# A change to a kernel

A Trainium2 kernel in raw Bass. Each change is traced through the code before it is run; then its result is given, and at the end why.

## The inputs

From the reference program:

~~~python
D_MODEL = 1024
BATCH = 1
SEQ = 512
DEPTH = 1
D_MIX = D_MODEL
DA_HEADS = 4
DA_HEAD_DIM = 64
DA_VAL_DIM = 2 * DA_HEAD_DIM
DA_QK = DA_HEADS * 2 * DA_HEAD_DIM
DA_WIDTH = DA_HEADS * DA_VAL_DIM
ML_HEADS = 4
ML_HEAD_DIM = (D_MIX - DA_WIDTH) // ML_HEADS
ML_WIDTH = ML_HEADS * ML_HEAD_DIM
ML_CONV = 4
ML_CHUNK = 64
IN_SPLITS = (DA_QK, DA_QK, DA_WIDTH, ML_WIDTH, ML_WIDTH, ML_WIDTH, ML_WIDTH, ML_HEADS, ML_HEADS)
N_IN = sum(IN_SPLITS)
MEM_LEN = 256
X_HEADS = 4
X_HEAD_DIM = D_MODEL // X_HEADS
N_GROUPS = 4
EXPERTS_PER_GROUP = 8
N_EXPERTS = N_GROUPS * EXPERTS_PER_GROUP
TOP_K = 2
D_EXPERT = 512
MOE_BLOCK = 128
Q_BLOCK = 128
ROPE_THETA = 10000.0
EPS = 1e-6
DEPTH_2 = 2
D_CONV = 512
CONV_WIDTH = 31
N_HEADS = 8
D_HEAD_OUT = 64
D_ATTN = N_HEADS * D_HEAD_OUT
D_MIX_2 = D_CONV + D_ATTN
Q_LORA = 256
KV_LORA = 128
N_IDX_HEADS = 8
D_IDX = 64
TOPK_MAX = 256
N_BUCKETS = 32
MAX_DISTANCE = 128
D_IN_PROJ = sum(SPLIT_SIZES)
_drawn_inputs = setup_inputs
def setup_inputs(seed=0):
    out = dict(first_inputs(seed))
    for name, value in second_inputs(seed + 1).items():
        if name != "x":
            out[name + "_2"] = value
    return out
def setup_inputs(seed=0):
    import zlib
    import numpy as np
    out = dict(_drawn_inputs(seed))
    spreads = {}
    factors = {'ml_conv_b': 3.072,
     'ml_norm_g': 3.132,
     'norm_x_g': 4.985,
     'norm_mem_g': 5.74,
     'b_router_group': 11.576,
     'b_router_expert': 5.286,
     'conv_b_2': 3.305,
     'conv_ln_b_2': 4.816,
     'q_norm_g_2': 3.356}
    for name, (base, spread) in spreads.items():
        noise = np.random.default_rng([zlib.crc32(name.encode()), seed]).standard_normal(out[name].shape)
        drawn = base * np.exp(spread * noise) if base else spread * noise
        out[name] = jnp.asarray(drawn.astype(out[name].dtype))
    for name, factor in factors.items():
        out[name] = (out[name] * factor).astype(out[name].dtype)
    return out
~~~

## The kernel

This version passes the check below. Parts that the changes do not touch are left out, as marked.

~~~python
import math
from contextlib import ExitStack
import numpy as np
import concourse.bass as bass
from concourse import mybir
F32 = mybir.dt.float32
U32 = mybir.dt.uint32
ALU = mybir.AluOpType
ACT = mybir.ActivationFunctionType
AX = mybir.AxisListType
T = 512
D = 1024
EPS = 1e-6
BIG = -1.0e30
TAKEN = -3.0e38
SLOTS = 5
NE = 32
CAP = 512
BLK = 64
# ... lines 20 to 22 left out
    at, n = {}, 0
    for name, w in fields:
        at[name] = (n, w)
# ... lines 26 to 45 left out
        self.at = {}
        self.plan = None
    def step(self, *name):
        self.value += self.by
        if name:
            assert name not in self.at, name
            self.at[name] = self.value
        return self.sem, self.by
    def done(self, *name):
        return self.sem, (1 if self.plan is None else self.plan[name])
    def last(self):
        return self.sem, self.value
    def again(self):
        self.plan, self.at, self.value = self.at, {}, 0
# ... lines 60 to 63 left out
    def wait_ge(self, sem, value):
        if self.seen.get(sem.name, 0) < value:
            self.seen[sem.name] = value
            self.e.wait_ge(sem, value)
# ... lines 68 to 81 left out
    def take(self, pe, count, *name, among=range(8)):
        turn = self.turn.get(among, 0)
        self.turn[among] = turn + 1
        i = among[turn % len(among)]
        if self.full[i] is not None:
            c, n = self.full[i]
            pe.wait_ge(*c.done(*n))
        self.full[i] = (count, name)
        self.of[name] = i
        return self.views[i]
    def at(self, *name):
        return self.views[self.of[name]]
# ... lines 94 to 114 left out
    def at(self, name, *shape):
        return self.views[self.slot[name]](*shape)
    def landed(self, name):
        return self.counts[self.slot[name]].done(*name)
# ... lines 119 to 124 left out
def product(pe, o, pairs, first=True, last=True):
    for j, (l, r) in enumerate(pairs):
        i = pe.e.matmul(o, l, r, start=first and j == 0, stop=last and j == len(pairs) - 1)
    return i
def build(nc, a, out):
    with ExitStack() as ctx:
        k = Kernel()
        k.nc, k.a, k.out = nc, a, out
        arena = ctx.enter_context(nc.sbuf_tensor("arena", [128, NFREE], F32))
        def view(at, *shape):
            n = 1
            for s in shape:
                n *= s
            assert at + n <= NFREE, (at, shape)
            v = arena[:, at:at + n]
            if len(shape) == 2:
                v = v.rearrange("p (a b) -> p a b", a=shape[0])
            elif len(shape) == 3:
                v = v.rearrange("p (a b c) -> p a b c", a=shape[0], b=shape[1])
            return v
        counts = []
        def count(name, by=1):
# ... lines 147 to 149 left out
        k.view = view
# ... lines 151 to 153 left out
        k.u_d = nc.dram_tensor("bias_rows", [8, 384], F32).ap()
# ... lines 155 to 158 left out
        k.tab, k.scat, k.fh_in, k.ki_in = (count(n, 16) for n in ("tab", "scat", "fh_in", "ki_in"))
# ... lines 160 to 163 left out
        k.over = {n: ctx.enter_context(nc.semaphore("over_" + n))
                  for n in ("idx", "gather", "w1", "w3", "w2", "pe", "act", "dve", "y")}
        k.banks = Banks([ctx.enter_context(nc.psum_tensor(f"bank{i}", [128, 512], F32))[:, :] for i in range(8)])
        k.ring = Ring([lambda *s, at=i * 4096: view(at, *s) for i in range(SLOTS)],
                      [count(f"ring{i}", 16) for i in range(SLOTS)])
# ... lines 169 to 172 left out
        def C(name, lo=0, hi=None):
            at, w = C_AT[name]
            return cst[:, at + lo:at + (w if hi is None else hi)]
        def P(name, lo=0, hi=None):
            at, w = P_AT[name]
            return prm[:, at + lo:at + (w if hi is None else hi)]
        k.C, k.P = C, P
        k.ident = C("ident")
# ... lines 181 to 184 left out
        k.HT = view(ht_at, 8, 512)
        k.MOD = view(ht_at + 4096, 4, 8)
        k.CACT = view(ht_at + 4128, 8)
        base = ht_at + 4136
        used = [NFREE - 600]
        def small(n):
            at = used[0]
            used[0] += n
            return view(at, n)
# ... lines 194 to 213 left out
def memory(k, view, small, base, ht_at):
# ... lines 215 to 264 left out
    at = [base]
# ... lines 266 to 281 left out
    k.xt = [next_(8, BLK) for j in range(2)]
# ... lines 283 to 285 left out
    at[0] = base + 9216
# ... lines 287 to 303 left out
    k.CS, k.RK = next_(5, 32), next_(4, 32)
    k.Y01 = [view(moe_at + j * 4096, 4, 1024) for j in range(2)]
# ... lines 306 to 319 stand in the diff
    k.KVT = view(q + 1536, 4, 128)
    k.KI = view(q + 2048, 512)
    k.csq = view(q + 2048, 512)
    k.WI = view(q + 2560, 4, 8)
    k.MADD = view(q + 2592, 4, 512)
# ... lines 325 to 331 stand in the diff
    k.tmp.append(view(q + 8888, 512))
    k.junk2 = view(q + 6688, 1024)
# ... lines 334 to 338 left out
    k.var = small(4)
# ... lines 340 to 355 left out
    P, R = k.pe, k.ring
# ... lines 357 to 387 left out
def pe_features(k, pe, tag, xn, nt, among=range(8)):
# ... lines 389 to 396 left out
def pe_mod(k, pe, l, part):
# ... lines 398 to 400 left out
    for c in range(8):
        i = product(pe, b[:, c:c + 1], [(acc[:, c, :], k.C("ones", 0, 1))])
    i.then_inc(*k.pe.step("mod", l, part))
def pe_gate(k, pe, l, n):
# ... lines 405 to 412 stand in the diff
    product(pe, b, [(k.HT[:, c, t * 128:(t + 1) * 128], w[:, c, :]) for c in range(8)]).then_inc(*k.pe.step(*name))
def pe_mixer_in(k, pe):
    P, A, V, B, R = k.pe, k.act, k.dve, k.banks, k.ring
    pe.wait_ge(*A.done("hT", "mix", 6))
    pe.wait_ge(*V.done("hT", "mix", 7))
# ... lines 418 to 447 left out
def pe_diff_attention(k, pe):
    P, A, V, B = k.pe, k.act, k.dve, k.banks
# ... lines 450 to 452 left out
    for tick in range(2 * 15 + 7):
        for s, phase in live(tick, 16, 2, 6):
            h, t = divmod(s, 4)
            nk = (t + 1) * 128
# ... lines 457 to 474 left out
    P, A, V, B = k.pe, k.act, k.dve, k.banks
    b = B.take(pe, V, "gs")
    pe.wait_ge(*A.done("g3"))
    for j, src in ((0, k.gp[3]), (1, k.gp[5])):
# ... lines 479 to 483 left out
    for tick in range(2 * 3 + 3):
# ... lines 485 to 502 left out
    P, A, V, B, R = k.pe, k.act, k.dve, k.banks, k.ring
# ... lines 504 to 522 left out
    B, R = k.banks, k.ring
# ... lines 524 to 532 left out
    P, A, V, B, R = k.pe, k.act, k.dve, k.banks, k.ring
# ... lines 534 to 544 left out
    for tick in range(7 + 6):
# ... lines 546 to 574 left out
def pe_router(k, pe):
    P, A, V, B, R = k.pe, k.act, k.dve, k.banks, k.ring
# ... lines 577 to 593 left out
    for j, m in enumerate((0, 64)):
        b = B.take(pe, V, "lt", j)
        pe.wait_ge(*A.done("lg"))
# ... lines 597 to 602 stand in the diff
    product(pe, b[:, 0:128], [(k.C("ones"), flat)])
    product(pe, b[:, 128:256], [(k.C("before"), flat)]).then_inc(*P.step("cnt"))
# ... lines 605 to 607 left out
    pe.e.transpose(b[:, 32:64], k.TR[0:32, :], k.ident[0:32, 0:32]).then_inc(*P.step("idx"))
def pe_expert_up(k, pe, e):
    P, V, B, R = k.pe, k.dve, k.banks, k.ring
# ... lines 611 to 627 left out
    P, A, V, B, R = k.pe, k.act, k.dve, k.banks, k.ring
# ... lines 629 to 665 left out
def act_features(k, act, tag, nt, dst, scale, bias=None):
    for f in range(0, 8, 2):
        act.wait_ge(*k.pe.done("hT", tag, f))
        act.e.activation(dst[:, f, 0:nt * 128], k.banks.at("hT", tag, f)[:, 0:nt * 128], ACT.Identity,
                         scale=scale[:, f:f + 1],
# ... lines 671 to 675 left out
    P, A, V, B = k.pe, k.act, k.dve, k.banks
# ... lines 677 to 699 left out
    act.e.activation(g0, g0, ACT.Exp, scale=-1.0).then_inc(*A.step())
    act.wait_ge(*A.last())
    act.e.activation(g0, g0, ACT.Ln, bias=1.0).then_inc(*A.step("softplus"))
    act.wait_ge(*V.done("g3"))
    act.e.activation(g3, g3, ACT.Exp, scale=-1.0).then_inc(*A.step("g3"))
def act_diff_attention(k, act):
    P, A, V, B = k.pe, k.act, k.dve, k.banks
    for tick in range(2 * 15 + 5):
# ... lines 708 to 722 left out
def act_mlstm(k, act):
    P, A, V, B = k.pe, k.act, k.dve, k.banks
    act.wait_ge(*V.done("gs"))
    for tick in range(2 * 3 + 2):
        for h, phase in live(tick, 4, 2, 1):
# ... lines 728 to 730 left out
            else:
                act.wait_ge(*V.done("nbm", h))
                for s in range(4):
                    lo = s * 128
                    bias = k.GS[:, s * 4 + h:s * 4 + h + 1]
# ... lines 736 to 739 left out
                    act.e.activation(k.wt[s][:, lo:lo + 128], NBM[:, lo:lo + 128], ACT.Exp,
                                     bias=bias).then_inc(*A.step("wt", h, s))
def act_mem(k, act):
    P, A, B = k.pe, k.act, k.banks
# ... lines 744 to 760 left out
def act_cross(k, act):
    P, A, V, B = k.pe, k.act, k.dve, k.banks
# ... lines 763 to 770 left out
    for tick in range(7 + 6):
        for s, phase in live(tick, 8, 1, 5):
            h, v = divmod(s, 2)
            xs = k.XS[:, s % 8, :]
            if phase == 0:
                act.wait_ge(*V.done("xs", s))
                for u in range(2):
                    if s >= 4:
                        act.wait_ge(*P.done("xt", s - 4))
                    i = act.e.activation(k.px[(2 * s + u) % 8], B.at("xs", s)[:, 256 * u:256 * u + 256], ACT.Exp,
                                         bias=xs[:, u:u + 1], accum_out=xs[:, 2 + u:3 + u])
                i.then_inc(*A.step("xs", s))
            elif phase == 3:
                if h >= 2:
                    act.wait_ge(*P.done("xv", h - 2, 1))
                act_copy(k, act, k.PX[h % 2][:, :, v * 256:v * 256 + 256], B.at("xt", s).rearrange("p (m q) -> p m q", m=2),
                         "xt", s)
            elif phase == 5 and v == 1:
# ... lines 789 to 794 stand in the diff
            act_row_store(k, act, t - 1)
# ... lines 796 to 799 left out
def act_router(k, act):
    P, A, V, B = k.pe, k.act, k.dve, k.banks
    act.wait_ge(*V.done("tab"))
    act.e.dma_start(k.tab_d.rearrange("(p c) o -> p (c o)", p=128), k.TAB).then_inc(*k.tab.step("clear"))
    for f in range(1, 8, 2):
        act_copy(k, act, k.HT[:, f, :], B.at("hT", "f", f), "hT", "f", f)
# ... lines 806 to 811 stand in the diff
    act.e.activation(k.ex, k.ex, ACT.Exp).then_inc(*A.step("ex"))
    act.wait_ge(*k.scat.done(7))
    act.e.dma_start(k.TR[0:32, :].bitcast(U32), k.tab_d[0:NE * CAP, :].rearrange(
        "(e s) o -> e (s o)", e=NE)[:, 0:128]).then_inc(*k.tab.step("slots"))
def act_first(k, act):
    P, A, V, a = k.pe, k.act, k.dve, k.a
# ... lines 818 to 845 left out
def dve_features(k, dve, tag, nt, dst, scale, bias=None):
# ... lines 847 to 868 left out
def dve_mod(k, dve, l, part):
    V = k.dve
# ... lines 871 to 874 left out
    else:
# ... lines 876 to 879 left out
        dve.e.tensor_tensor(dst, dst, k.P(f"gpre{l}"), ALU.mult).then_inc(*V.step("scale", l))
def dve_next_mod(k, dve, i):
# ... lines 882 to 884 left out
    if i < 8:
        l, part, n = MODS[i]
# ... lines 887 to 892 stand in the diff
        dve.wait_ge(*P.done("swap", g))
        dve.e.tensor_tensor(tmp, B.at("swap", g), C("sin"), ALU.mult).then_inc(*V.step("swap", g))
        dve.e.tensor_tensor(raw, raw, C("cos"), ALU.mult).then_inc(*V.step())
        dve.wait_ge(*V.last())
        dve.e.tensor_tensor((k.QT if g < 4 else k.KT)[:, g % 4, :], raw, tmp, ALU.add).then_inc(*V.step("rot", g))
# ... lines 898 to 954 left out
def dve_diff_attention(k, dve):
    P, A, V, B, C = k.pe, k.act, k.dve, k.banks, k.C
    for tick in range(2 * 15 + 7):
# ... lines 958 to 965 left out
                    dve.e.tensor_tensor(b[:, nk - 128:nk], b[:, nk - 128:nk], C("causal"), ALU.add).then_inc(*V.step("dac", s, m))
# ... lines 967 to 988 left out
    P, A, V, B, C = k.pe, k.act, k.dve, k.banks, k.C
    dve_copy(k, dve, k.GS, B.at("gs")[:, 0:32], "gs")
    em = k.GS[:, 16:32].rearrange("p (t h) -> p t h", t=4)
    for tick in range(2 * 3 + 3):
# ... lines 993 to 1022 left out
    P, A, V, G, B = k.pe, k.act, k.dve, k.pool, k.banks
# ... lines 1024 to 1030 left out
    P, A, V, G = k.pe, k.act, k.dve, k.pool
# ... lines 1032 to 1069 left out
    P, V, B = k.pe, k.dve, k.banks
# ... lines 1071 to 1088 left out
    V = k.dve
# ... lines 1090 to 1095 left out
    P, A, V, B = k.pe, k.act, k.dve, k.banks
# ... lines 1097 to 1103 left out
    for tick in range(7 + 6):
# ... lines 1105 to 1127 left out
    P, A, V, B, C = k.pe, k.act, k.dve, k.banks, k.C
# ... lines 1129 to 1224 left out
    P, A, V, B = k.pe, k.act, k.dve, k.banks
# ... lines 1226 to 1234 left out
    P, V, B = k.pe, k.dve, k.banks
# ... lines 1236 to 1240 left out
    P, A, V, G = k.pe, k.act, k.dve, k.pool
# ... lines 1242 to 1261 left out
    pool.e.tensor_tensor(ss, ss, k.C("half").broadcast_to([128, ss.shape[1]]), ALU.pow).then_inc(*k.pool.step("root", *name))
# ... lines 1263 to 1281 left out
    P, A, V = k.pe, k.act, k.dve
# ... lines 1283 to 1314 left out
    P, A, V, B, C, o = k.pe, k.act, k.dve, k.banks, k.C, k.over
# ... lines 1316 to 1320 left out
    xg, xt, hs, ht, yb = k.xg[0][0:BLK, :], k.xt[0], k.hs[0][0:BLK, :], k.ht[0], k.yb[0]
# ... lines 1322 to 1396 left out
def sp_second(k, sp):
    P, A, V, R = k.pe, k.act, k.dve, k.ring
# ... lines 1399 to 1406 left out
    for l in range(2):
        w_in = rows(k.a[f"w2_in{l}"], 8, 2504)
        def cols(name, lo, hi, end):
# ... lines 1410 to 1418 left out
        k.QQ[l] = R.at(("qq", l), 8, 512)
# ... lines 1420 to 1425 left out
    sp.wait_ge(*V.done("x2", 1, 3))
    sp.e.dma_start(k.out.rearrange("(t p) d -> p t d", p=128), k.X).then_inc(*k.o_out.step("out"))
# ... lines 1428 to 1442 stand in the diff
        b = B.take(pe, k.dve if j else k.act, "hT", l, t, j, among=among)
        for f in range(4):
            i = pe.e.transpose(b[:, f * 128:(f + 1) * 128], xn[:, 4 * j + f, :], k.ident)
# ... lines 1446 to 1452 stand in the diff
    product(pe, b[:, 0:456], [(k.HT[:, c, t * 128:(t + 1) * 128], w[:, c, :]) for c in range(8)]).then_inc(*k.pe.step("c", l, t))
def pe_index_scores(k, pe, l, t):
# ... lines 1455 to 1461 stand in the diff
    B, R = k.banks, k.ring
    b = B.take(pe, k.act, "o2", l, t, n, among=among) if half else B.at("o2", l, t, n)
    w = R.at((f"w2_out{l}", half), 4, 1024)
    pe.wait_ge(*R.landed((f"w2_out{l}", half)))
    i = product(pe, b, [(k.YT2[:, 4 * half + c, t * 128:(t + 1) * 128], w[:, c, n * 512:(n + 1) * 512]) for c in range(4)],
                bool(half), not half)
    i.then_inc(*(k.pe.step("o2 attention", l, t, n) if half else k.pe.step("o2", l, t, n)))
def pe_attend(k, pe, l):
    P, A, V, B, R = k.pe, k.act, k.dve, k.banks, k.ring
    w_uv = R.at(("w_uv", l), 8, 64)
    for tick in range(TICKS):
        for s, phase in live(tick, len(ATTEND), 2, 8):
            t, h0, g = ATTEND[s]
            nk = (t + 1) * 128
            q = slice(t * 128, (t + 1) * 128)
            half = h0 // 4
# ... lines 1478 to 1498 left out
            elif phase == 8 and (h0 + g) % 4 == 0:
# ... lines 1500 to 1507 left out
                i.then_inc(*P.step("uv", l, t, half))
        if tick in GC_AT:
            pe.wait_ge(*R.landed(("gc", l)))
            f = GC_AT[tick]
# ... lines 1512 to 1517 stand in the diff
def pe_layer(k, pe, l):
    P, A, V, B, R = k.pe, k.act, k.dve, k.banks, k.ring
# ... lines 1520 to 1539 stand in the diff
    pe.wait_ge(*V.done("cT", l, 1))
# ... lines 1541 to 1551 stand in the diff
        pe_by_feature(k, pe, ("ga2", l, f), A, R.at(("ga", l), 8, 512), f, k.HT)
    w = R.at(("w_uq", l), 2, 1024)
    pe.wait_ge(*R.landed(("w_uq", l)))
    for h in range(8):
# ... lines 1556 to 1579 stand in the diff
    for f in range(4):
        b = B.take(pe, V, "pw", l, f, among=(4, 5))
        product(pe, b, [(w[:, c, f * 128:(f + 1) * 128], k.YC[:, c, :]) for c in range(4)]).then_inc(*P.step("pw", l, f))
    pe.wait_ge(*V.done("uv", l, 3, 1))
# ... lines 1584 to 1586 left out
    for t in range(4):
        for n in range(2):
            pe_out_part(k, pe, l, t, n, 0, None)
# ... lines 1590 to 1602 stand in the diff
    scale, shift, b = k.MOD[:, 2 * l + 1, :], k.MOD[:, 2 * l, :], k.banks.at("hT", l, t, 0)
    act.wait_ge(*k.pe.done("hT", l, t, 0))
    for f in range(4):
        i = act.e.activation(k.HT[:, f, t * 128:(t + 1) * 128], b[:, f * 128:(f + 1) * 128], ACT.Identity,
                             scale=scale[:, f:f + 1], bias=shift[:, f:f + 1])
    i.then_inc(*k.act.step("hT", l, t, 0))
def act_c(k, act, l, t):
    A, b = k.act, k.banks.at("c", l, t)
    act.wait_ge(*k.pe.done("c", l, t))
    if t:
        act.wait_ge(*A.done("csq", l, t - 1))
    act.e.activation(k.csq[:, 0:256], b[:, 0:256], ACT.Square, scale=1.0 / 16, accum_out=k.c_ss[t][:, 0:1])
    act.e.activation(k.csq[:, 256:384], b[:, 256:384], ACT.Square, scale=128 ** -0.5,
                     accum_out=k.c_ss[t][:, 1:2]).then_inc(*A.step("csq", l, t))
def act_glu(k, act, l, f):
    act.wait_ge(*k.pe.done("g", l, f))
    if f:
        act.wait_ge(*k.dve.done("u", l, f - 1))
    act.e.activation(k.tmp[0], k.banks.at("g", l, f), ACT.Sigmoid).then_inc(*k.act.step("g", l, f))
R_TILES = (1, 2, 3, 8)
def act_index_scores(k, act, l, t):
    nk = (t + 1) * 128
# ... lines 1625 to 1631 left out
def act_attend(k, act, l):
    P, A, V, B = k.pe, k.act, k.dve, k.banks
    for tick in range(TICKS):
        for s, phase in live(tick, len(ATTEND), 2, 6):
            t, h0, g = ATTEND[s]
            nk = (t + 1) * 128
            ds, E, half = k.DS[:, s % 8, :], k.tmp[s % 4], h0 // 4
            if phase == 1:
                act.wait_ge(*V.done("as", l, s))
                for j in range(g):
                    e = E[:, j * nk:(j + 1) * nk]
                    i = act.e.activation(e, e, ACT.Exp, scale=-1.0 if g == 1 else 1.0, bias=ds[:, j:j + 1],
# ... lines 1644 to 1718 stand in the diff
                n = phase // 2
                act.wait_ge(*V.done("first", t, n))
                act.wait_ge(*A.last())
                act.e.activation(k.junky, k.X[:, t, :], ACT.Square,
                                 accum_out=k.y_ss[:, n, t:t + 1]).then_inc(*A.step("sq", "first", n, t))
    for l in range(2):
        act_layer(k, act, l)
def dve_ht(k, dve, l, t):
    scale, shift, b = k.MOD[:, 2 * l + 1, :], k.MOD[:, 2 * l, :], k.banks.at("hT", l, t, 1)
    dve.wait_ge(*k.pe.done("hT", l, t, 1))
    for f in range(4):
        i = dve.e.tensor_scalar(k.HT[:, 4 + f, t * 128:(t + 1) * 128], b[:, f * 128:(f + 1) * 128],
                                scale[:, 4 + f:5 + f], shift[:, 4 + f:5 + f], ALU.mult, ALU.add)
    i.then_inc(*k.dve.step("hT", l, t, 1))
def dve_c_raw(k, dve, l, t):
    ss, b = k.c_ss[t], k.banks.at("c", l, t)
    dve.wait_ge(*k.act.done("csq", l, t))
    dve.e.tensor_scalar(ss, ss, 1.0, EPS, ALU.mult, ALU.add).then_inc(*k.dve.step("ms", "c", l, t))
    dve.e.tensor_copy(k.KIT[:, t, :].rearrange("p (a d) -> p a d", a=2),
                      b[:, 384:448].unsqueeze(1).broadcast_to([128, 2, 64]))
    dve.e.tensor_scalar(k.WI[:, t, :], b[:, 448:456], 512 ** -0.5, None, ALU.mult).then_inc(*k.dve.step())
def dve_c(k, dve, l, t):
    ss, b = k.c_ss[t], k.banks.at("c", l, t)
    dve.wait_ge(*k.pool.done("root", "c", l, t))
    dve.e.tensor_scalar(k.KVT[:, t, :], b[:, 256:384], ss[:, 1:2], None, ALU.mult)
    dve.e.tensor_scalar(k.CQT[:, t, :], b[:, 0:256], ss[:, 0:1], None, ALU.mult).then_inc(*k.dve.step("c", l, t))
def dve_glu(k, dve, l, f):
    dve.wait_ge(*k.act.done("g", l, f))
# ... lines 1747 to 1753 stand in the diff
            dve.e.tensor_scalar(yc, x, cw, k.P(f"convb{l}", f, f + 1), ALU.mult, ALU.add).then_inc(*V.step("tap", l, f, j))
        else:
            dve.wait_ge(*V.done("tap", l, f, j - 1))
            dve.e.scalar_tensor_tensor(out=yc, in0=x, scalar=cw, in1=yc, op0=ALU.mult, op1=ALU.add).then_inc(
                *V.step("tap", l, f, j))
def dve_index_scores(k, dve, l, t):
    V = k.dve
    nk = (t + 1) * 128
    S = k.MADD[:, t, 0:nk]
    for h in range(8):
        n = 8 * (3 - t) + h
        r, w = k.tmp[R_TILES[n % 4]][:, 0:nk], k.WI[:, t, h:h + 1]
        dve.wait_ge(*k.act.done("is", l, t, h))
        if h == 0:
            dve.e.tensor_scalar(S, r, w, None, ALU.mult).then_inc(*V.step("is", l, n))
# ... lines 1769 to 1786 stand in the diff
        for s, phase in live(tick, len(ATTEND), 2, 8):
            t, h0, g = ATTEND[s]
            nk = (t + 1) * 128
            w = min(nk, 256)
            ds, E, half = k.DS[:, s % 8, :], k.tmp[s % 4], h0 // 4
# ... lines 1792 to 1821 left out
            elif phase == 8 and (h0 + g) % 4 == 0:
                ga = k.GA[:, 2 * half:2 * half + 2, t * 128:(t + 1) * 128]
# ... lines 1824 to 1857 stand in the diff
            ins = dve.e.tensor_scalar(dst, B.at("cT", l, i), k.P(f"qg{l}", 1, 2), None, ALU.mult)
        else:
# ... lines 1860 to 1887 stand in the diff
        dve.e.tensor_tensor(k.GC[:, f, :], k.GC[:, f, :], B.at("pw", l, f), ALU.mult).then_inc(*V.step("pw", l, f))
    for t in range(4):
        ss, yv, x = k.ps[t][:, 4 * l:4 * l + 1], k.YV[t % 2], k.X[:, t, :]
        dve.wait_ge(*A.done("sq", "post", l, t))
        dve.e.tensor_scalar(ss, ss, 1.0 / D, EPS, ALU.mult, ALU.add).then_inc(*V.step("ms", "post", l, t))
        dve.wait_ge(*G.done("root", "post", l, t))
# ... lines 1894 to 1896 left out
        if l == 0:
# ... lines 1898 to 1905 stand in the diff
        for t, phase in live(tick, 4, 1, 4):
# ... lines 1907 to 1928 left out
def pool_second(k, pool):
    for tick in range(3 + 4):
        for t, phase in live(tick, 4, 1, 3):
            if phase in (1, 3):
                pool_root(k, pool, k.y_ss[:, phase // 2, t:t + 1], "first", phase // 2, t)
# ... lines 1934 to 1939 stand in the diff
        for t in range(4):
# ... lines 1941 to 1952 left out
        at, w = C_AT[name]
# ... lines 1954 to 1989 left out
def arrange(inputs):
# ... lines 1991 to 1993 left out
        at, w = P_AT[name]
        prm[:v.shape[0], at:at + w] = v
    def cols(v, k=8):
# ... lines 1997 to 2048 left out
~~~

## The check

Each version is built for the chip and then run in the instruction-level simulator with its race detector on. The run must end, and the outputs must be finite and agree with the reference within bounds. A version can fail by a data race, a semaphore race, a deadlock, NaN or inf, wrong values, a read of memory that it has not written, or a refusal by the build. The simulator fills memory that was never written with NaN and refuses most reads of bytes that still belong to an earlier tile. The race detector takes semaphore waits and drains, with what follows from them, as order. Queue order serves between TensorE's matmuls and transposes, except in the row-tile case below; on another engine it does not order a compute instruction's write after an earlier compute instruction's read, whatever the distance. It also counts as data races, when nothing orders them, two engines on one PSUM bank and 32-partition quadrant, reads included; two matmuls from different row tiles of one tiling mode into one bank and quadrant; and two Pool instructions in which different Q7 cores both read or both write the same 16 partitions, the cores being counted from each operand's start partition. A wait on an engine's compute instruction covers its earlier compute instructions. Most reads of SBUF or PSUM bytes last written under another tensor's name are refused, padding included.

## Change 1, to the kernel above

~~~diff
--- before.py
+++ after.py
@@ -306,14 +306,16 @@
     k.junky = view(moe_at + 8192, 1024)
     k.gfin = view(moe_at + 9216, 1024)
     k.y_ss = view(moe_at + 10240, 2, 4)
-    k.TB = view(base, 8, 256)
-    k.YT2 = view(base + 2048, 8, 512)
-    k.GC = view(base + 2048, 4, 512)
-    k.GA = view(base + 4096, 4, 512)
-    k.YC = view(base + 6144, 4, 512)
-    k.XN2 = view(base + 6144, 4, 1024)
-    k.PADC = view(base + 8192, 4, 542)
-    q = base + 8192 + 2168
+    k.TB = view(base + 17712, 8, 256)
+    k.FH = view(base + 12288, 8, 256)
+    k.nrel = small(8)
+    k.YT2 = view(base, 8, 512)
+    k.GC = view(base, 4, 512)
+    k.GA = view(base + 2048, 4, 512)
+    k.YC = view(base + 4096, 4, 512)
+    k.XN2 = view(base + 4096, 4, 1024)
+    k.PADC = view(base + 6144, 4, 542)
+    q = base + 6144 + 2168
     k.CQ = view(q, 2, 512)
     k.jk = view(q, 1024)
     k.KV = view(q + 1024, 512)
@@ -325,7 +327,6 @@
     k.KIT = view(q + 2592 + 512, 4, 128)
     k.CQT = view(q + 7712, 4, 256)
     k.QI = view(q + 4640, 4, 512)
-    k.FH = view(q + 4640, 8, 256)
     k.YV = [view(q + 4640 + j * 1024, 1024) for j in range(2)]
     k.QQ = [None, None]
     k.tmp = [view(q + 6688 + j * 512, 512) for j in range(4)] + [view(q + 4640 + j * 512, 512) for j in range(4)]
@@ -405,8 +406,8 @@
     b = k.banks.take(pe, k.dve, "gc", l, n)
     pe.wait_ge(*k.dve.done("ada", l, 2, n))
     product(pe, b, [(k.C("ones"), k.gacc)]).then_inc(*k.pe.step("gc", l, n))
-def pe_by_feature(k, pe, name, count, w, f, src):
-    b = k.banks.take(pe, count, *name)
+def pe_by_feature(k, pe, name, count, w, f, src, among=range(8)):
+    b = k.banks.take(pe, count, *name, among=among)
     product(pe, b, [(w[:, c, f * 128:(f + 1) * 128], src[:, c, :]) for c in range(8)]).then_inc(*k.pe.step(*name))
 def pe_by_token(k, pe, name, count, w, t):
     b = k.banks.take(pe, count, *name)
@@ -597,6 +598,12 @@
         for t in range(4):
             i = pe.e.transpose(b[:, t * 36:t * 36 + 36], k.LR[m:m + 36, t * 128:(t + 1) * 128], k.ident[m:m + 36, m:m + 36])
         i.then_inc(*P.step("lt", j))
+    pe.wait_ge(*k.fh_in.done("fh"))
+    for g in range(4):
+        b = B.take(pe, A, "fl", g)
+        for q in range(2):
+            i = product(pe, b[:, q * 256:(q + 1) * 256], [(k.C("flip"), k.FH[:, 2 * g + q, :])])
+        i.then_inc(*P.step("fl", g))
     b = B.take(pe, V, "cnt")
     flat = k.AS.rearrange("p t e -> p (t e)")
     pe.wait_ge(*V.done("as"))
@@ -789,6 +796,8 @@
                 act_copy(k, act, k.OT[:, 2 * h + 1, :], B.at("xv", h, 1), "xv", h, 1)
     act.wait_ge(*P.done("xs", 7))
     act.e.dma_start(k.gain, k.a["gffn"].broadcast_to([128, 1024])).then_inc(*k.gain_in.step("ffn"))
+    act.wait_ge(*P.done("xt", 7))
+    act.e.dma_start(k.FH, bass.AP(k.u_d.tensor, 0, [[1, 128], [384, 8], [1, 256]])).then_inc(*k.fh_in.step("fh"))
     for t in range(4):
         act_squares(k, act, k.junkf, k.f_ss, "f", ("o", "w_xo"), t)
         if t:
@@ -806,6 +815,14 @@
     act.wait_ge(*P.done("lg"))
     act.e.copy(k.LR[0:36, :], B.at("lg")[0:36, :])
     act.e.copy(k.LR[64:100, :], B.at("lg")[64:100, :]).then_inc(*A.step("lg"))
+    act.wait_ge(*V.done("nrel"))
+    for g in range(4):
+        act.wait_ge(*P.done("fl", g))
+        for q in range(2):
+            h = 2 * g + q
+            i = act.e.activation(k.TB[:, h, :], B.at("fl", g)[:, q * 256:(q + 1) * 256], ACT.Identity, scale=1.0,
+                                 bias=k.nrel[:, h:h + 1])
+        i.then_inc(*A.step("fl", g))
     act.wait_ge(*V.done("ge"))
     act.e.activation(k.GE, k.GE, ACT.Exp).then_inc(*A.step("ge"))
     act.wait_ge(*V.done("ex"))
@@ -887,6 +904,7 @@
         dve_ada(k, dve, l, part, n, k.macc[:, n * 512:(n + 1) * 512])
 def dve_mixer_in(k, dve):
     P, A, V, B, C = k.pe, k.act, k.dve, k.banks, k.C
+    dve.e.tensor_scalar(k.nrel, k.P("rel31"), -1.0, None, ALU.mult).then_inc(*V.step("nrel"))
     dve.wait_ge(*k.c2_in.done("consts"))
     for g in range(8):
         raw, tmp = k.raw[g % 2], k.rt[g % 2]
@@ -1428,15 +1446,29 @@
     sp.wait_ge(*k.o_out.done("out"))
 ATTEND = [(t, h0, g) for t, g in ((0, 4), (1, 2), (2, 1), (3, 1)) for h0 in range(0, 8, g)]
 TICKS = 2 * (len(ATTEND) - 1) + 9
-GC_AT = {6: 0, 12: 1, 18: 2, 24: 3}
+GC_AT = {1: 0, 3: 1, 6: 2, 9: 3}
 EARLY = (0, 1, 2, 3)
-HT_BANKS = ((6, 7), (0, 1), (2, 3), (6, 7))
-def pe_glu(k, pe, l, f):
-    for name in ("u", "g"):
+HT_BANKS = ((6, 7), (0, 1), (2, 3), (0, 1))
+C_BANKS = ((4,), (5,), (2,), (3,))
+LN_AT = {"mu": 12, "sub": 13, "var": 17, "rstd": 20, "scale": 21}
+def pe_glu(k, pe, l, f, names=("u", "g"), among=range(8)):
+    for name in names:
         pe.wait_ge(*k.ring.landed((name, l)))
-        pe_by_feature(k, pe, (name, l, f), k.dve if name == "u" else k.act, k.ring.at((name, l), 8, 512), f, k.HT)
+        pe_by_feature(k, pe, (name, l, f), k.dve if name == "u" else k.act, k.ring.at((name, l), 8, 512), f, k.HT, among)
+def pe_first_glu(k, pe, l, last):
+    for name, count in (("u", k.dve), ("g", k.act)):
+        w = k.ring.at((name, l), 8, 512)
+        b = k.banks.at(name, l, 0) if last else k.banks.take(pe, count, name, l, 0, among=(6,) if name == "u" else (7,))
+        pe.wait_ge(*k.ring.landed((name, l)))
+        for t in (3,) if last else (0, 2):
+            pe.wait_ge(*k.act.done("hT", l, t, 0))
+            pe.wait_ge(*k.dve.done("hT", l, t, 1))
+        cols = slice(384, 512) if last else slice(0, 384)
+        i = product(pe, b[:, cols], [(w[:, c, 0:128], k.HT[:, c, cols]) for c in range(8)])
+        if last:
+            i.then_inc(*k.pe.step(name, l, 0))
 def pe_ht(k, pe, l, t):
-    B, among = k.banks, HT_BANKS[t] if l else (4, 5, 6, 7)
+    B, among = k.banks, HT_BANKS[t]
     xn = k.XN2[:, t, :].rearrange("p (q k) -> p k q", k=8)
     pe.wait_ge(*k.dve.done("xn", l, t))
     for j in range(2):
@@ -1446,7 +1478,7 @@
         i.then_inc(*k.pe.step("hT", l, t, j))
 def pe_c(k, pe, l, t):
     w = k.ring.at(("c", l), 8, 456)
-    b = k.banks.take(pe, k.dve, "c", l, t, among=tuple(range(8)) if l else (4, 5, 6, 7))
+    b = k.banks.take(pe, k.dve, "c", l, t, among=C_BANKS[t])
     pe.wait_ge(*k.ring.landed(("c", l)))
     pe.wait_ge(*k.act.done("hT", l, t, 0))
     pe.wait_ge(*k.dve.done("hT", l, t, 1))
@@ -1455,7 +1487,7 @@
     nk = (t + 1) * 128
     for h in range(8):
         m = h % 2
-        b = k.banks.take(pe, k.act, "is", l, t, h)
+        b = k.banks.take(pe, k.act, "is", l, t, h, among=range(7))
         product(pe, b[:, 0:nk], [(k.QI[64 * m:64 * m + 64, h // 2, t * 128:(t + 1) * 128],
                                   k.KI[64 * m:64 * m + 64, 0:nk])]).then_inc(*k.pe.step("is", l, t, h))
 def pe_out_part(k, pe, l, t, n, half, among):
@@ -1512,6 +1544,23 @@
             b = B.take(pe, A, "gc2", l, f, among=(6, 7))
             product(pe, b, [(R.at(("gc", l), 8, 512)[:, c, f * 128:(f + 1) * 128], k.HT[:, c, :])
                             for c in range(8)]).then_inc(*P.step("gc2", l, f))
+        if tick == LN_AT["mu"]:
+            b = B.take(pe, V, "mu", l, among=(6, 7))
+            pe.wait_ge(*V.done("tap", l, 1, 30))
+            pe.wait_ge(*k.pool.done("sum", l, 3, 30))
+            product(pe, b, [(k.C("mean"), k.YC[:, f, :]) for f in range(4)]).then_inc(*P.step("mu", l))
+        if tick == LN_AT["var"]:
+            b = B.take(pe, V, "var", l, among=(6, 7))
+            pe.wait_ge(*A.done("ysq", l, 3))
+            for t in range(4):
+                i = product(pe, b[:, t:t + 1], [(k.PADC[:, f, t * 128:(t + 1) * 128], k.C("mean", 0, 1)) for f in range(4)])
+            i.then_inc(*P.step("var", l))
+        if tick == LN_AT["rstd"]:
+            b = B.take(pe, V, "rstd", l, among=(6, 7))
+            pe.wait_ge(*k.pool.done("root", "var", l))
+            for t in range(4):
+                i = product(pe, b[:, t * 128:(t + 1) * 128], [(k.var[:, t:t + 1].broadcast_to([128, 128]), k.ident)])
+            i.then_inc(*P.step("rstd", l))
         if tick in (32, 36):
             pe.wait_ge(*V.done("uv", l, 0, 1))
             pe_out_part(k, pe, l, 0, (tick - 32) // 4, 1, (6, 7))
@@ -1520,20 +1569,21 @@
     if l == 0:
         pe_ht(k, pe, l, 0)
         pe_ht(k, pe, l, 1)
+    pe_ht(k, pe, l, 2)
+    pe_first_glu(k, pe, l, False)
+    pe_ht(k, pe, l, 3)
     pe_c(k, pe, l, 0)
-    pe_ht(k, pe, l, 2)
-    pe_c(k, pe, l, 1)
-    pe_ht(k, pe, l, 3)
-    pe_c(k, pe, l, 2)
-    pe_c(k, pe, l, 3)
-    pe_glu(k, pe, l, 0)
+    pe_first_glu(k, pe, l, True)
+    for t in (1, 2, 3):
+        pe_c(k, pe, l, t)
+    pe_glu(k, pe, l, 1, ("u",))
     for i, src in enumerate((k.CQT[:, :, 0:128], k.CQT[:, :, 128:256], k.KVT, k.KIT)):
         b = B.take(pe, V if i % 2 else A, "cT", l, i)
         pe.wait_ge(*V.done("c", l, 3))
         for t in range(4):
             ins = pe.e.transpose(b[:, t * 128:(t + 1) * 128], src[:, t, :], k.ident)
         ins.then_inc(*P.step("cT", l, i))
-    pe_glu(k, pe, l, 1)
+    pe_glu(k, pe, l, 1, ("g",))
     w = R.at(("w_qidx", l), 2, 512)
     pe.wait_ge(*R.landed(("w_qidx", l)))
     pe.wait_ge(*A.done("cT", l, 0))
@@ -1541,11 +1591,12 @@
     for f in range(4):
         b = B.take(pe, A, "qi", l, f)
         product(pe, b, [(w[:, c, f * 128:(f + 1) * 128], k.CQ[:, c, :]) for c in range(2)]).then_inc(*P.step("qi", l, f))
-    pe_glu(k, pe, l, 2)
+    pe_glu(k, pe, l, 2, ("u",), (7,))
     pe.wait_ge(*A.done("qi", l, 3))
     pe.wait_ge(*V.done("cT", l, 3))
     for t in (3, 2, 1):
         pe_index_scores(k, pe, l, t)
+    pe_glu(k, pe, l, 2, ("g",), (0,))
     pe_glu(k, pe, l, 3)
     pe.wait_ge(*R.landed(("ga", l)))
     for f in range(4):
@@ -1556,24 +1607,10 @@
         b = B.take(pe, A, "qq", l, h)
         product(pe, b, [(w[:, c, h * 128:(h + 1) * 128], k.CQ[:, c, :]) for c in range(2)]).then_inc(*P.step("qq", l, h))
     pe_attend(k, pe, l)
-    pe.wait_ge(*V.done("uv", l, 2, 1))
-    for n in range(2):
-        pe_out_part(k, pe, l, 1, n, 1, (0, 1))
-    b = B.take(pe, V, "mu", l, among=(4, 5))
-    pe.wait_ge(*V.done("tap", l, 3, 30))
-    product(pe, b, [(k.C("mean"), k.YC[:, f, :]) for f in range(4)]).then_inc(*P.step("mu", l))
-    pe_out_part(k, pe, l, 2, 0, 1, (2, 3))
-    b = B.take(pe, V, "var", l, among=(4, 5))
-    pe.wait_ge(*A.done("ysq", l, 3))
-    for t in range(4):
-        i = product(pe, b[:, t:t + 1], [(k.tmp[f][:, t * 128:(t + 1) * 128], k.C("mean", 0, 1)) for f in range(4)])
-    i.then_inc(*P.step("var", l))
-    pe_out_part(k, pe, l, 2, 1, 1, (2, 3))
-    b = B.take(pe, V, "rstd", l, among=(4, 5))
-    pe.wait_ge(*k.pool.done("root", "var", l))
-    for t in range(4):
-        i = product(pe, b[:, t * 128:(t + 1) * 128], [(k.var[:, t:t + 1].broadcast_to([128, 128]), k.ident)])
-    i.then_inc(*P.step("rstd", l))
+    for t in (1, 2):
+        pe.wait_ge(*V.done("uv", l, t, 1))
+        for n in range(2):
+            pe_out_part(k, pe, l, t, n, 1, (2 * t - 2, 2 * t - 1))
     w = R.at(("w_pw2", l), 4, 512)
     pe.wait_ge(*R.landed(("w_pw2", l)))
     pe.wait_ge(*A.done("yc", l, 3))
@@ -1590,13 +1627,6 @@
         if l == 0 and t > 1:
             pe_ht(k, pe, 1, t - 2)
 def pe_second(k, pe):
-    P, V, B = k.pe, k.dve, k.banks
-    pe.wait_ge(*k.fh_in.done("fh"))
-    for g in range(4):
-        b = B.take(pe, V, "fl", g, among=EARLY)
-        for q in range(2):
-            i = product(pe, b[:, q * 256:(q + 1) * 256], [(k.C("flip"), k.FH[:, 2 * g + q, :])])
-        i.then_inc(*P.step("fl", g))
     for l in range(2):
         pe_layer(k, pe, l)
 def act_ht(k, act, l, t):
@@ -1644,75 +1674,93 @@
                                          accum_out=ds[:, 4 + j:5 + j])
                 i.then_inc(*A.step("ae", l, s))
             elif phase == 4:
-                if s >= 2:
-                    act.wait_ge(*P.done("av", l, s - 2))
+                act.wait_ge(*(P.done("av", l, s - 2) if s >= 2 else k.pool.done("sum", l, 3, 27 + s)))
                 act_copy(k, act, k.tmp[4 + s % 2][:, 0:g * nk], B.at("at", l, s)[:, 0:g * nk], "at", l, s)
             elif phase == 6 and (h0 + g) % 4 == 0:
                 act.wait_ge(*P.done("av", l, s))
-                if t:
-                    act.wait_ge(*P.done("uv", l, t - 1, half))
+                act.wait_ge(*(P.done("uv", l, t - 1, half) if t else k.pool.done("sum", l, 3, 29 + half)))
                 act.e.activation(k.tmp[6 + half], B.at("ao", l, t, half), ACT.Identity, scale=k.P(f"kvg{l}"),
                                  bias=0.0).then_inc(*A.step("ao", l, t, half))
         if tick - 1 in GC_AT:
             f = GC_AT[tick - 1]
             act_copy(k, act, k.GC[:, f, :], B.at("gc2", l, f), "gc2", l, f)
+        if tick == LN_AT["sub"]:
+            for f in range(4):
+                act.wait_ge(*(V.done("sub", l, f) if f < 3 else V.done("mu", l)))
+                act.e.activation(k.PADC[:, f, 0:512], k.YC[:, f, :], ACT.Square).then_inc(*A.step("ysq", l, f))
+def act_tap(k, act, l, i):
+    f, j = 2 + i // 31, i % 31
+    x, w = k.PADC[:, f, j:j + 512], k.P(f"convw{l}", f * 31 + j, f * 31 + j + 1)
+    if j == 0:
+        act.wait_ge(*k.dve.done("u", l, f))
+        act.e.activation(k.YC[:, f, :], x, ACT.Identity, scale=w,
+                         bias=k.P(f"convb{l}", f, f + 1)).then_inc(*k.act.step("prod", l, f, j))
+    else:
+        n = i - f + 1
+        if n >= 4:
+            g, m = 2 + (n - 4) // 30, (n - 4) % 30 + 1
+            act.wait_ge(*k.pool.done("sum", l, g, m))
+        act.e.activation(k.tmp[4 + n % 4], x, ACT.Identity, scale=w, bias=0.0).then_inc(*k.act.step("prod", l, f, j))
+GATE_AFTER = {20: 0, 27: 1, 34: 2, 41: 3}
+QUERY_AFTER = {43 + 2 * h: h for h in range(8)}
 def act_layer(k, act, l):
     P, A, V, B = k.pe, k.act, k.dve, k.banks
     if l == 0:
         act_ht(k, act, l, 0)
         act_ht(k, act, l, 1)
+        act_ht(k, act, l, 2)
+    act_ht(k, act, l, 3)
     act_c(k, act, l, 0)
-    act_ht(k, act, l, 2)
-    act_c(k, act, l, 1)
-    act_ht(k, act, l, 3)
-    act_c(k, act, l, 2)
-    act_c(k, act, l, 3)
     act_glu(k, act, l, 0)
+    for t in (1, 2, 3):
+        act_c(k, act, l, t)
     for i, dst, gain in ((0, k.CQ[:, 0, :], k.P(f"qg{l}", 0, 1)), (2, k.KV, k.P(f"kvg{l}"))):
         act.wait_ge(*P.done("cT", l, i))
         act.e.activation(dst, B.at("cT", l, i), ACT.Identity, scale=gain, bias=0.0).then_inc(*A.step("cT", l, i))
     act_glu(k, act, l, 1)
     for f in range(4):
         act_copy(k, act, k.QI[:, f, :], B.at("qi", l, f), "qi", l, f)
-    act_glu(k, act, l, 2)
     for t in (3, 2, 1):
         act_index_scores(k, act, l, t)
-    act_glu(k, act, l, 3)
-    for f in range(4):
-        act.wait_ge(*P.done("ga2", l, f))
-        act.e.activation(k.GA[:, f, :], B.at("ga2", l, f), ACT.Silu).then_inc(*A.step("ga2", l, f))
-    for h in range(8):
-        act.wait_ge(*P.done("qq", l, h))
-        act.e.activation(k.QQ[l][:, h, :], B.at("qq", l, h), ACT.Copy, scale=128 ** -0.5).then_inc(*A.step("qq", l, h))
+    act_glu(k, act, l, 2)
+    for i in range(62):
+        act_tap(k, act, l, i)
+        if i == 12:
+            act_glu(k, act, l, 3)
+        if i in GATE_AFTER:
+            f = GATE_AFTER[i]
+            act.wait_ge(*P.done("ga2", l, f))
+            act.e.activation(k.GA[:, f, :], B.at("ga2", l, f), ACT.Silu).then_inc(*A.step("ga2", l, f))
+        if i in QUERY_AFTER:
+            h = QUERY_AFTER[i]
+            act.wait_ge(*P.done("qq", l, h))
+            act.e.activation(k.QQ[l][:, h, :], B.at("qq", l, h), ACT.Copy, scale=128 ** -0.5).then_inc(*A.step("qq", l, h))
     act_attend(k, act, l)
-    for f in range(4):
-        act.wait_ge(*(V.done("sub", l, f) if f < 3 else V.done("mu", l)))
-        act.e.activation(k.tmp[f], k.YC[:, f, :], ACT.Square).then_inc(*A.step("ysq", l, f))
-    for f in range(4):
-        act.e.activation(k.GC[:, f, :], k.GC[:, f, :], ACT.Silu).then_inc(*A.step("gcs", l, f))
     for f in range(4):
         act.wait_ge(*(V.done("ln", l, f) if f < 3 else V.done("rstd", l)))
         act.e.activation(k.YC[:, f, :], k.YC[:, f, :], ACT.Silu, scale=k.P(f"lng{l}", f, f + 1),
                          bias=k.P(f"lnb{l}", f, f + 1)).then_inc(*A.step("yc", l, f))
+    for f in range(4):
+        act.e.activation(k.GC[:, f, :], k.GC[:, f, :], ACT.Silu).then_inc(*A.step("gcs", l, f))
     for t in range(4):
         yv = k.YV[t % 2]
         if t >= 2:
             act.wait_ge(*V.done("x2", l, t - 2))
         for n in range(2):
             act_copy(k, act, yv[:, n * 512:(n + 1) * 512], B.at("o2", l, t, n), "o2", l, t, n)
-        act.wait_ge(*A.last())
+        if l == 0 and t == 3:
+            act_ht(k, act, 1, 1)
+        act.wait_ge(*A.done("o2", l, t, 1))
         act.e.activation(k.jk, yv, ACT.Square, accum_out=k.ps[t][:, 4 * l:4 * l + 1]).then_inc(*A.step("sq", "post", l, t))
-        if l == 0 and t > 1:
-            act_ht(k, act, 1, t - 2)
         if l == 0:
+            if t > 1:
+                act_ht(k, act, 1, 2 * (t - 2))
             act.wait_ge(*V.done("x2", l, t))
             if t:
                 act.wait_ge(*A.done("sq", "pre", t - 1))
             act.e.activation(k.junk2, k.X[:, t, :], ACT.Square, accum_out=k.n_ss[t]).then_inc(*A.step("sq", "pre", t))
 def act_second(k, act):
     P, A, V = k.pe, k.act, k.dve
-    act.wait_ge(*P.done("dn", NE - 1))
-    act.e.dma_start(k.FH, bass.AP(k.u_d.tensor, 0, [[1, 128], [384, 8], [1, 256]])).then_inc(*k.fh_in.step("fh"))
     for tick in range(3 + 3):
         for t, phase in live(tick, 4, 1, 2):
             if phase != 1:
@@ -1747,7 +1795,7 @@
     dve.e.tensor_tensor(k.PADC[:, f, 30:542], k.tmp[0], k.banks.at("u", l, f), ALU.mult).then_inc(*k.dve.step("u", l, f))
 def dve_taps(k, dve, l, first, end):
     V = k.dve
-    for f, j in (divmod(i, 31) for i in range(first, min(end, 124))):
+    for f, j in (divmod(i, 31) for i in range(first, end)):
         yc, x, cw = k.YC[:, f, :], k.PADC[:, f, j:j + 512], k.P(f"convw{l}", f * 31 + j, f * 31 + j + 1)
         if j == 0:
             dve.wait_ge(*V.done("u", l, f))
@@ -1769,18 +1817,20 @@
         else:
             dve.wait_ge(*V.done("is", l, n - 1))
             dve.e.scalar_tensor_tensor(out=S, in0=r, scalar=w, in1=S, op0=ALU.mult, op1=ALU.add).then_inc(*V.step("is", l, n))
-def dve_best_keys(k, dve, l, t):
+def dve_best_keys(k, dve, l, t, rounds=range(16)):
     V, nk = k.dve, (t + 1) * 128
     S, m8 = k.MADD[:, t, 0:nk], k.M8[:, t - 1, :]
-    dve.wait_ge(*V.done("is", l, 8 * (3 - t) + 7))
-    dve.e.tensor_tensor(S[:, nk - 128:nk], S[:, nk - 128:nk], k.C("causal"), ALU.add).then_inc(*V.step())
-    for r in range(16):
+    for r in rounds:
+        if r == 0:
+            dve.wait_ge(*V.done("is", l, 8 * (3 - t) + 7))
+            dve.e.tensor_tensor(S[:, nk - 128:nk], S[:, nk - 128:nk], k.C("causal"), ALU.add).then_inc(*V.step())
         dve.wait_ge(*V.last())
         dve.e.max(m8, S).then_inc(*V.step())
         dve.wait_ge(*V.last())
         dve.e.match_replace(S, m8, S, TAKEN).then_inc(*V.step())
-    dve.wait_ge(*V.last())
-    dve.e.tensor_scalar(S, S, -2.0e38, BIG, ALU.is_gt, ALU.mult).then_inc(*V.step("top", l, t))
+        if r == 15:
+            dve.wait_ge(*V.last())
+            dve.e.tensor_scalar(S, S, -2.0e38, BIG, ALU.is_gt, ALU.mult).then_inc(*V.step("top", l, t))
 def dve_attend(k, dve, l, tap):
     P, A, V, B = k.pe, k.act, k.dve, k.banks
     for tick in range(TICKS):
@@ -1824,34 +1874,39 @@
                 dve.wait_ge(*P.done("uv", l, t, half))
                 dve.e.tensor_tensor(ga, ga, B.at("uv", l, t, half)[:, 0:256].rearrange("p (c q) -> p c q", c=2),
                                     ALU.mult).then_inc(*V.step("uv", l, t, half))
-        n = 2 if tick % 2 else 1
-        dve_taps(k, dve, l, tap, tap + n)
-        tap += n
-    dve_taps(k, dve, l, tap, 124)
+        if tick < 8:
+            dve_taps(k, dve, l, tap + tick, tap + tick + 1)
+        if tick == LN_AT["sub"]:
+            for f in range(4):
+                yc = k.YC[:, f, :]
+                dve.wait_ge(*P.done("mu", l))
+                dve.e.tensor_tensor(yc, yc, B.at("mu", l), ALU.subtract).then_inc(
+                    *(V.step("sub", l, f) if f < 3 else V.step("mu", l)))
+        if tick == LN_AT["var"]:
+            dve.wait_ge(*P.done("var", l))
+            dve.e.tensor_scalar(k.var, B.at("var", l)[:, 0:4], 1.0, EPS, ALU.mult, ALU.add).then_inc(*V.step("var", l))
+        if tick == LN_AT["scale"]:
+            for f in range(4):
+                yc = k.YC[:, f, :]
+                dve.wait_ge(*P.done("rstd", l))
+                dve.e.tensor_tensor(yc, yc, B.at("rstd", l), ALU.mult).then_inc(
+                    *(V.step("ln", l, f) if f < 3 else V.step("rstd", l)))
 def dve_layer(k, dve, l):
     P, A, V, G, B = k.pe, k.act, k.dve, k.pool, k.banks
     if l == 0:
         dve_ht(k, dve, l, 0)
         dve_ht(k, dve, l, 1)
+        dve_ht(k, dve, l, 2)
+    dve_ht(k, dve, l, 3)
+    dve.e.memset(k.PADC[:, :, 0:30], 0.0).then_inc(*V.step())
     dve_c_raw(k, dve, l, 0)
-    dve_ht(k, dve, l, 2)
+    dve_glu(k, dve, l, 0)
     dve_c(k, dve, l, 0)
-    dve_c_raw(k, dve, l, 1)
-    dve_ht(k, dve, l, 3)
     for t in (1, 2, 3):
+        dve_taps(k, dve, l, 7 * t - 7, 7 * t)
+        dve_c_raw(k, dve, l, t)
         dve_c(k, dve, l, t)
-        if t < 3:
-            dve_c_raw(k, dve, l, t + 1)
-    if l == 0:
-        for g in range(4):
-            dve.wait_ge(*P.done("fl", g))
-            for q in range(2):
-                h = 2 * g + q
-                i = dve.e.tensor_scalar(k.TB[:, h, :], B.at("fl", g)[:, q * 256:(q + 1) * 256], k.P("rel31", h, h + 1), None,
-                                        ALU.subtract)
-            i.then_inc(*V.step("fl", g))
-    dve.e.memset(k.PADC[:, :, 0:30], 0.0).then_inc(*V.step())
-    dve_glu(k, dve, l, 0)
+    dve_taps(k, dve, l, 21, 28)
     for i, dst in ((1, k.CQ[:, 1, :]), (3, k.KI)):
         dve.wait_ge(*P.done("cT", l, i))
         if i == 1:
@@ -1860,28 +1915,20 @@
             ins = dve.e.tensor_copy(dst, B.at("cT", l, i))
         ins.then_inc(*V.step("cT", l, i))
     dve.e.tensor_copy(k.MADD[:, 0, 0:128], k.C("causal")).then_inc(*V.step("madd", l))
-    dve_taps(k, dve, l, 0, 20)
+    dve_taps(k, dve, l, 28, 31)
     dve_glu(k, dve, l, 1)
-    dve_taps(k, dve, l, 20, 44)
-    dve_glu(k, dve, l, 2)
+    dve_taps(k, dve, l, 31, 51)
     for t in (3, 2, 1):
         dve_index_scores(k, dve, l, t)
-    dve_best_keys(k, dve, l, 3)
+    dve_best_keys(k, dve, l, 3, range(2))
+    dve_glu(k, dve, l, 2)
+    dve_best_keys(k, dve, l, 3, range(2, 12))
     dve_glu(k, dve, l, 3)
+    dve_best_keys(k, dve, l, 3, range(12, 16))
     dve_best_keys(k, dve, l, 2)
     dve_best_keys(k, dve, l, 1)
-    dve_taps(k, dve, l, 44, 46)
-    dve_attend(k, dve, l, 46)
-    for f in range(4):
-        yc = k.YC[:, f, :]
-        dve.wait_ge(*P.done("mu", l))
-        dve.e.tensor_tensor(yc, yc, B.at("mu", l), ALU.subtract).then_inc(*(V.step("sub", l, f) if f < 3 else V.step("mu", l)))
-    dve.wait_ge(*P.done("var", l))
-    dve.e.tensor_scalar(k.var, B.at("var", l)[:, 0:4], 1.0, EPS, ALU.mult, ALU.add).then_inc(*V.step("var", l))
-    for f in range(4):
-        yc = k.YC[:, f, :]
-        dve.wait_ge(*P.done("rstd", l))
-        dve.e.tensor_tensor(yc, yc, B.at("rstd", l), ALU.mult).then_inc(*(V.step("ln", l, f) if f < 3 else V.step("rstd", l)))
+    dve_taps(k, dve, l, 51, 54)
+    dve_attend(k, dve, l, 54)
     for f in range(4):
         dve.wait_ge(*P.done("pw", l, f))
         dve.wait_ge(*A.done("gcs", l, f))
@@ -1898,8 +1945,8 @@
             dve_mean_square(k, dve, k.n_ss[t], D, "pre", t)
             dve.wait_ge(*G.done("root", "pre", t))
             dve.e.tensor_scalar(k.XN2[:, t, :], x, k.n_ss[t], None, ALU.mult).then_inc(*V.step("xn", 1, t))
-            if t in (1, 2):
-                dve_ht(k, dve, 1, t - 1)
+            for u in ((), (0,), (1, 2), ())[t]:
+                dve_ht(k, dve, 1, u)
 def dve_second(k, dve):
     P, A, V, G = k.pe, k.act, k.dve, k.pool
     for tick in range(3 + 5):
@@ -1934,6 +1981,12 @@
     for l in range(2):
         for t in range(4):
             pool_root(k, pool, k.c_ss[t], "c", l, t)
+        for f in (2, 3):
+            for j in range(1, 31):
+                yc, n = k.YC[:, f, :], 30 * (f - 2) + j - 1
+                pool.wait_ge(*k.act.done("prod", l, f, j))
+                pool.wait_ge(*k.pool.last())
+                pool.e.tensor_tensor(yc, yc, k.tmp[4 + n % 4], ALU.add).then_inc(*k.pool.step("sum", l, f, j))
         pool.wait_ge(*k.dve.done("var", l))
         pool.e.tensor_tensor(k.var, k.var, k.C("half").broadcast_to([128, 4]), ALU.pow).then_inc(
             *k.pool.step("root", "var", l))
~~~

### Trace

1. Hunks in order.
- Layout: YT2, GC, GA, YC, XN2, PADC and `q` move down 2048 words. TB goes to `base + 17712`, FH to `base + 12288`, and `nrel = small(8)` is new.
- `pe_by_feature` takes `among`.
- Router: PE flip products "fl", ACT adds `nrel` into TB, and the FH DMA moves to the end of cross attention.
- `dve_mixer_in` writes nrel.
- New HT_BANKS, C_BANKS, GC_AT, LN_AT, and `pe_first_glu` on banks 6 and 7.
- Index scores use `range(7)`. Layer norm moves into `pe_attend`, with squares in PADC.
- `pe_layer` is reordered. ACT makes the tap products of f=2,3, Pool sums them, and gates and queries are interleaved.
- Order of `act_ht`/`dve_ht` across layers, DVE taps cut to 62, and `dve_best_keys` split by rounds.

2. Layout of the second block. YT2 is base..4096, with GC its first half and GA its second. YC is 4096..6144, PADC is 6144..8312, q = base+8312, and tmp[8] ends at q+9400 = base+17712. TB starts there, so TB touches no second-block tile. XN2 is 4096..8192: tiles 0 and 1 under YC, tiles 2 and 3 under PADC. The PADC memset follows `dve_ht(k, dve, l, 3)`, which waits for PE "hT" l,3,1, hence all transposes of XN2. That closes it.

3. Does TB survive from the router to attention, and is FH's place free? `moe_at`, the router tiles and the expert tiles are in lines left out. FH is 8×256 words, the size of eight 256-wide `px` tiles, and its DMA waits for "xs" 7 and "xt" 7, the last PE read of px. Whether that is the overlay cannot be proved. The writer of `u_d` is left out as well. Both stay open.

4. nrel: `tensor_scalar(k.nrel, k.P("rel31"), -1.0, ...)` runs before the "consts" wait. P parameters are used earlier by `dve_features`, so the load was probably awaited; the line is hidden. ACT waits "nrel" before `bias=k.nrel[:, h:h + 1]`. Adding the negative equals the old subtract. ACT may read PSUM and write SBUF.

5. Router cycle? PE: lt 0, lt 1, fl 0..3, cnt. ACT: lg, fl, then the wait for "ge". PE's fl needs only fh_in and bank releases, and ACT's fl comes before any wait on something after fl. No cycle. The removed DVE wait on "fl" is replaced because DVE's attention work waits on ACT steps later than fl.

6. `pe_first_glu`. Not last: u in bank 6, columns 0:384, waits for hT of 0 and 2. On ACT and DVE, hT 1 is stepped before hT 2 in both layers, so it is covered. Between the halves `pe_ht` 3 takes (0,1) and `pe_c` 0 takes (4,), so 6 and 7 keep their data. The last half writes 384:512 with start=True. Per the Trainium skill's PSUM page, `first_mm` clears bits and not data, so columns 0:384 stay. The increment is on the last matmul, after the earlier ones. Closed.

7. Bank rotation over `range(8)`, u1 at turn n: cT n+1..n+4, g1 n+5, qi n+6..n+9. g1 is never u1's bank. qi 2 reuses bank n and waits V "u",1; DVE needs ACT g1, issued before QI copies. u2 sits in bank 7 and index scores rotate over 0..6, so 24 takes never hit it. g2 in bank 0 waits for an "is" release by ACT. u3 is n+10, g3 n+11, ga2 n+12..n+15, qq n+16..n+23. qq 2 hits u3's bank and waits V "u",3, which needs ACT g3 at i=12. ACT before i=12 waits for u2 and Pool sums only. No deadlock.

8. Tap product indices. f=2, j=1: i=1, n=0, tmp[4]. f=2, j=30: n=29. f=3, j=1: i=32, n=30, and Pool's `30 * (f - 2) + j - 1` = 30. Last: n=59, tmp[7]. For n=4 the wait is sum(2,1), index 0; for n=34 it is g=3, m=1, index 30. Each is four back, the same slot. f=3, j=0 does not take a slot.

9. Does tmp[4..7] (q+4640..6688) clobber QI? `act_tap` follows `act_index_scores`, whose evacuations follow the PE reads of QI through t=1, h=7. Attention reuse: s=0 waits sum(3,27), n=56, tmp[4]; s=1 waits 28, tmp[5]; half 0 waits 29, tmp[6]; half 1 waits 30, tmp[7]. All four are the last users. Pool adds its in-place YC with `k.pool.last()` waits and one start partition, so Q7 cores do not cross.

10. Taps on DVE: 0..21 in three groups, 21..28, 28..31, 31..51, 51..54, then ticks 0..7 give 54..61. That is 62, so f=0,1 are complete. `("tap", l, 1, 30)` exists.

11. Layer norm. PE tick 12 waits the tap and sum(3,30), whose products are all issued before `act_attend`. DVE tick 13 subtracts after P "mu". ACT tick 13 squares into PADC: f=0,1 were read by DVE taps (covered by V "sub"). Do ACT's own reads of f=2,3 race with its write? V "sub" follows P "mu", which follows Pool sum(3,30), which follows A "prod" 3,30; ordered. PE tick 17 waits "ysq" 3, DVE var, Pool root, PE tick 20, DVE tick 21. Each wait points back.

12. Banks (6,7) in attention: gc2 ×4, mu X, var Y, rstd X, o2 at 32 Y, o2 at 36 X. rstd's take waits V "mu", the last subtract; o2 at 36 waits V "rstd". gc2 2 is read at ACT tick 7 before mu's take at 12. ACT's later Silu of GC reads its own copies: the mu and var takes waited on them, and ACT waits V "rstd", so the read is ordered.

13. Layer crossing. DVE at t=2 writes xn 1,2, then hT 1 and 2; ACT does hT 0 at t=2, hT 1 and hT 2 at t=3 before "sq pre" 3. PE reaches `pe_ht(1, 2)` after its out loop, needing xn 1,2, which needs only "sq pre" 2. DVE then makes xn 3 after ACT's "sq pre" 3, and PE `pe_ht` 3 comes after first_glu, which needs hT 2. It advances. The changed `A.done("o2", l, t, 1)` still covers both YV halves. junk2 over tmp[0] in layer 1 is ordered through xn 3.

14. Split `dve_best_keys`: the causal add is only at r == 0, the threshold only at r == 15, and every round starts with `V.last()`, even after a glu. The ring loads are left out; u and g are two of three consecutive loads with c, so using them first adds no dependence.

15. Weighing. Every printed chain closes. The riskiest new printed access is ACT squaring into PADC, closed by `act.wait_ge(*(V.done("sub", l, f) ...))` behind Pool's last sum. What remains is TB and FH against hidden router and expert tiles, and FH's early read of `u_d`; a fault there would be a race or wrong values. The forecast is a pass.

Verdict before the run: it passes the check (chance of passing: 66 in 100).

### Result

The version passed the check. It also gave the right result on a Trainium2 chip.

## Why change 1 passed

A near version failed with a data race:

~~~text
RaceCondition: Single-core race (core 0)
WRITE(arena) without proper synchronization with prior op READ(arena) which is Pool instruction #170, but this WRITE is only synchronized with Pool instructions through #169.
Prior Instruction I-11004 :  PL TensorTensor wait:S[pool]>=84 out=[dt.float32@arena_set+38178:[[53000, 128], [1, 512]]] in=[dt.float32@arena_set+38178:[[53000, 128], [1, 512]], dt.float32@arena_set+45498:[[53000, 128], [1, 512]]] op=AluOpType.add  update:S[pool]++1
Current Instruction I-8734 : ACT TensorCopy wait:S[pe]>=442 out=[dt.float32@arena_set+45498:[[53000, 128], [1, 512]]] in=[dt.float32@bank3_set:[[512, 128], [1, 512]]]  update:S[act]++1
~~~

From that version to this one:

~~~diff
--- before.py
+++ after.py
@@ -1597,5 +1597,5 @@
     for t in (3, 2, 1):
         pe_index_scores(k, pe, l, t)
-    pe_glu(k, pe, l, 2, ("g",))
+    pe_glu(k, pe, l, 2, ("g",), (0,))
     pe_glu(k, pe, l, 3)
     pe.wait_ge(*R.landed(("ga", l)))
@@ -1675,11 +1675,9 @@
                 i.then_inc(*A.step("ae", l, s))
             elif phase == 4:
-                if s >= 2:
-                    act.wait_ge(*P.done("av", l, s - 2))
+                act.wait_ge(*(P.done("av", l, s - 2) if s >= 2 else k.pool.done("sum", l, 3, 27 + s)))
                 act_copy(k, act, k.tmp[4 + s % 2][:, 0:g * nk], B.at("at", l, s)[:, 0:g * nk], "at", l, s)
             elif phase == 6 and (h0 + g) % 4 == 0:
                 act.wait_ge(*P.done("av", l, s))
-                if t:
-                    act.wait_ge(*P.done("uv", l, t - 1, half))
+                act.wait_ge(*(P.done("uv", l, t - 1, half) if t else k.pool.done("sum", l, 3, 29 + half)))
                 act.e.activation(k.tmp[6 + half], B.at("ao", l, t, half), ACT.Identity, scale=k.P(f"kvg{l}"),
                                  bias=0.0).then_inc(*A.step("ao", l, t, half))
~~~

The easiest place to break is the reuse of `k.tmp[4..7]`. The last products, n = 56 to 59, sit there until Pool adds them. `act_tap` waits only for the sum four back, so its last wait (n = 59) is for sum(3, 26). Products 56 to 59 are read by sums 27 to 30, and nothing in the taps covers those.

The near version's message shows this gap. The blamed write is at 45498. The sum's output is at 38178, which is 7320 lower, and that is exactly the distance from `YC[:, 3]` (base + 5632) to `tmp[4]` (base + 12952). The ACT copy out of `bank3_set` is likely the s = 0 `act_copy` of phase 4. It is ordered through Pool #169, matching sum 26, while #170 is sum 27. There `if s >= 2:` left s = 0 and 1 without a wait that covers Pool's last sums.

The passing version waits for `k.pool.done("sum", l, 3, 27 + s)`, which gives 27 and 28 for `tmp[4]` and `tmp[5]`. For t = 0 it waits for `29 + half`, which gives 29 and 30 for `tmp[6]` and `tmp[7]`. From s = 2 on, "av" s - 2 protects the buffer. The deciding rule, that a write needs an order after another engine's read, comes from the check's description and the message.

The trace in hindsight. The forecast was right. Step 9 decided it: it matched sums 27 to 30 with `tmp[4]` to `tmp[7]`, and step 8 gave the correct four-back waits. Steps 3, 4 and 14 rested on left-out lines: the router and expert layout, the writer of `u_d`, the parameter load, and the order of the ring loads. The pass settles that these cause no fault in this version under the check. Step 15 named the ACT squares into PADC as the riskiest access; the near version's run shows that the `tmp` reuse closed in step 9 was a real risk too.

To carry over. When a producer engine fills a rotating buffer for another engine and a later phase reuses its slots, check that the first reuse of each slot waits for the last consumer, because the rotation's own waits stop one full turn short.
